# A change to a kernel

A Trainium2 kernel in raw Bass. Each change is traced through the code before it is run; then its result is given, and at the end why.

## The inputs

From the reference program:

~~~python
D_MODEL = 1024
BATCH = 1
SEQ = 512
DEPTH = 1
DEC_BATCH = 8
DEC_SEQ = 1
PAST_LEN = 1024
PAGE_SIZE = 128
N_GROUPS = 3
GROUP_WINDOWS = (128, 512, 2048)
GROUP_DILATIONS = (1, 4, 16)
HEADS_PER_GROUP = 8
HEAD_DIM = 64
ATTN_WIDTH = HEADS_PER_GROUP * HEAD_DIM
QKV_WIDTH = N_GROUPS * ATTN_WIDTH
CONV_CH = D_MODEL
CONV_WIDTH = 31
D_FF = 4 * D_MODEL
BLOCK = 128
IN_WIDTH = 3 * QKV_WIDTH + 2 * CONV_CH + 2 * D_MODEL
EPS = 1e-6
ATTN_SCALE = 1.0 / math.sqrt(HEAD_DIM)
kernel_name = "dilated_swa_conformer_conv_gated_hybrid_step"
_drawn_inputs = setup_inputs
def setup_inputs(seed: int = 0) -> dict:
    key = jax.random.key(seed)
    ks = jax.random.split(key, 24)
    f32 = jnp.float32
    nrm = lambda k, shape, scale: jax.random.normal(k, shape, f32) * scale
    inp = {}
    inp['x_prompt'] = nrm(ks[0], (BATCH, SEQ, D_MODEL), 1.0)
    inp['x_sample'] = nrm(ks[1], (DEC_BATCH, DEC_SEQ, D_MODEL), 1.0)
    for g in range(N_GROUPS):
        lb = min(GROUP_WINDOWS[g], PAST_LEN)
        shape = (DEPTH, DEC_BATCH, lb, HEADS_PER_GROUP, HEAD_DIM)
        inp['cache_k%d' % (g + 1)] = nrm(ks[2 + 2 * g], shape, 1.0)
        inp['cache_v%d' % (g + 1)] = nrm(ks[3 + 2 * g], shape, 1.0)
    inp['state_conv'] = nrm(ks[8], (DEPTH, DEC_BATCH, CONV_WIDTH - 1, CONV_CH), 0.5)
    inp['norm1_g'] = 1.0 + nrm(ks[9], (DEPTH, D_MODEL), 0.05)
    inp['w_in'] = nrm(ks[10], (DEPTH, D_MODEL, IN_WIDTH), D_MODEL ** -0.5)
    inp['q_norm_g'] = 1.0 + nrm(ks[11], (DEPTH, N_GROUPS, HEAD_DIM), 0.05)
    inp['k_norm_g'] = 1.0 + nrm(ks[12], (DEPTH, N_GROUPS, HEAD_DIM), 0.05)
    inp['conv_w'] = nrm(ks[13], (DEPTH, CONV_WIDTH, CONV_CH), CONV_WIDTH ** -0.5)
    inp['conv_b'] = nrm(ks[14], (DEPTH, CONV_CH), 0.01)
    inp['conv_ln_g'] = 1.0 + nrm(ks[15], (DEPTH, CONV_CH), 0.05)
    inp['conv_ln_b'] = nrm(ks[16], (DEPTH, CONV_CH), 0.01)
    inp['w_attn_out'] = nrm(ks[17], (DEPTH, ATTN_WIDTH, D_MODEL), ATTN_WIDTH ** -0.5)
    inp['w_conv_out'] = nrm(ks[18], (DEPTH, CONV_CH, D_MODEL), CONV_CH ** -0.5)
    inp['w_o'] = nrm(ks[19], (DEPTH, D_MODEL, D_MODEL), D_MODEL ** -0.5)
    inp['norm2_g'] = 1.0 + nrm(ks[20], (DEPTH, D_MODEL), 0.05)
    inp['w_ff1'] = nrm(ks[21], (DEPTH, D_MODEL, D_FF), D_MODEL ** -0.5)
    inp['w_ff2'] = nrm(ks[22], (DEPTH, D_FF, D_MODEL), D_FF ** -0.5)
    return inp
def setup_inputs(seed=0):
    import zlib
    import numpy as np
    out = dict(_drawn_inputs(seed))
    spreads = {}
    factors = {'q_norm_g': 8.0, 'conv_b': 8.0, 'conv_ln_g': 2.84, 'conv_ln_b': 8.0}
    for name, (base, spread) in spreads.items():
        noise = np.random.default_rng([zlib.crc32(name.encode()), seed]).standard_normal(out[name].shape)
        drawn = base * np.exp(spread * noise) if base else spread * noise
        out[name] = __import__('jax').numpy.asarray(drawn.astype(out[name].dtype))
    for name, factor in factors.items():
        out[name] = (out[name] * factor).astype(out[name].dtype)
    return out
~~~

## The kernel

This version passes the check below. Parts that the changes do not touch are left out, as marked.

~~~python
from contextlib import ExitStack
import concourse.bass as bass
from concourse import mybir
F32 = mybir.dt.float32
F32R = mybir.dt.float32r
I32 = mybir.dt.int32
ALU = mybir.AluOpType
ACT = mybir.ActivationFunctionType
AX = mybir.AxisListType
P = 128
D = 1024
KT = D // P
TP = 512
NB = TP // P
TS = 8
T = TP + TS
HT = T // 2
G = 3
HEADS = 8
E = 64
AW = HEADS * E
# ... lines 22 to 28 left out
SROWS = (128, 128, 67)
SKEYS = sum(SROWS)
COL_Q, COL_K, COL_V = 0, G * AW, 2 * G * AW
COL_GA = 3 * G * AW
COL_GB = COL_GA + D
COL_GATE_A = COL_GB + D
# ... lines 35 to 44 stand in the diff
GLU_TAPS = 8
SLOT_TAPS = 3
# ... lines 47 to 49 left out
    cuts, at = [], 0
# ... lines 51 to 56 left out
def build_step(nc, x_prompt, x_sample, cache_k1, cache_v1, cache_k2, cache_v2, cache_k3, cache_v3,
# ... lines 58 to 61 left out
    cache_k, cache_v = (cache_k1, cache_k2, cache_k3), (cache_v1, cache_v2, cache_v3)
# ... lines 63 to 67 left out
    with ctx:
        def sem(name):
            return ctx.enter_context(nc.semaphore(name))
        BASE = 16512
# ... lines 72 to 78 left out
        x_high, pos = place("x_high", [P, KT, T], F32R, pos)
        x_low, pos = place("x_low", [P, KT, T], F32R, pos)
# ... lines 81 to 87 left out
        ident, pos = place("ident", [P, P], F32, pos)
        ones, pos = place("ones", [P, P], F32, pos)
        head_ones, pos = place("head_ones", [P, P], F32, pos)
        mask, pos = place("mask", [P, G, TP], F32, pos)
# ... lines 92 to 100 left out
        s_small, pos = place("s_small", [P, 16], F32, pos)
# ... lines 102 to 105 left out
        job_sum, pos = place("job_sum", [P, 2, 4], F32, pos)
        pos = (pos + 31) // 32 * 32
        UW = CW - 1 + T
# ... lines 109 to 111 left out
        attn, pos = place("attn", [P, 4, T], F32, pos)
        QR = pos
        at = QR
        x_tok, at = place("x_tok", [P, 5, D], F32, at)
        gain1, at = place("gain1", [P, D], F32, at)
        junk, at = place("junk", [P, D], F32, at)
        xn_tok, at = place("xn_tok", [P, 2, D], F32, at)
        chan_rows, at = place("chan_rows", [NCV, D], F32, at)
        state_rows, at = place("state_rows", [120, 2, D], F32, at)
        at = QR
        qk, at = place("qk", [P, 6, T], F32, at)
        square, at = place("square", [P, 2, T], F32, at)
        rstd, at = place("rstd", [P, 2, T], F32, at)
        v_feat, at = place("v_feat", [P, G, T], F32, at)
        k_tok, at = place("k_tok", [P, NB, G, P], F32, at)
        v_tok, at = place("v_tok", [P, NB, G, P], F32, at)
        new_tok, at = place("new_tok", [TS, 3, G, P], F32, at)
        probs, at = place("probs", [P, 2, 1280], F32, at)
# ... lines 130 to 135 stand in the diff
        c_high, _ = place("c_high", [P, KT, T], F32R, U0)
        at = QR
        c_low, at = place("c_low", [P, KT, T], F32R, at)
        KB = at
        kbuf, at = place("kbuf", [P, TS, AW], F32, at)
        qbuf, at = place("qbuf", [P, TS, AW], F32, at)
# ... lines 142 to 144 left out
        at = max(at, at2)
        gate_c, at = place("gate_c", [P, KT, T], F32, at)
        h_feat = nc.alloc_sbuf_tensor_at("h_feat", [P, KT, T], F32, offset=BASE + at - 4 * KT * T)
        GA = at
        gate_a, at = place("gate_a", [P, KT, T], F32, at)
        s_score, at = place("s_score", [P, G, TS * HEADS], F32, at)
        s_prob, at = place("s_prob", [TS * HEADS, SKEYS], F32, at)
        s_prob_t, at = place("s_prob_t", [P, G, TS * HEADS], F32, at)
        SMALL = at
        assert at <= 212863 - 64, at
        kbuf2, _ = place("kbuf2", [P, TS, AW], F32, GA)
        at = QR + 4 * T * 5
        ln_sq, at = place("ln_sq", [P, 2, T], F32, at)
        ln_sum, at = place("ln_sum", [P, T], F32, at)
        at = SMALL
        ln_rstd, at = place("ln_rstd", [P, T], F32, at)
        c_sum, at = place("c_sum", [P, T], F32, at)
        state_out, at = place("state_out", [CW - 1 + TS, D], F32, at)
        assert at <= 212863 - 64, at
        o_high = nc.alloc_sbuf_tensor_at("o_high", [P, 4, T], F32R, offset=BASE + U0 + 4 * KT * UW)
        o_low = nc.alloc_sbuf_tensor_at("o_low", [P, 4, T], F32R, offset=BASE + U0 + 4 * KT * UW + 16 * T)
        at = GA
        h_sq, at = place("h_sq", [P, 2, T], F32, at)
        h_ss, at = place("h_ss", [P, T], F32, at)
        h_rs2, at = place("h_rs2", [P, T], F32, at)
        relu, at = place("relu", [P, 2, T], F32, at)
        hid, at = place("hid", [P, 2, T], F32, at)
        assert at <= 212863 - 64, at
        hid_high, at = place("hid_high", [P, 16, T], F32R, U0)
        hid_low, at = place("hid_low", [P, 16, T], F32R, at)
        assert at <= GA - 4 * KT * T, (at, GA)
        y_feat, at = place("y_feat", [P, 2, T], F32, GA + 4 * T * 8)
        y_tok, at = place("y_tok", [P, 2, NB, P], F32, at)
        ys_tok, at = place("ys_tok", [TS, 2, P], F32, at)
        assert at <= 212863 - 64, at
        ps = ctx.enter_context(nc.psum_tensor("ps", [P, 8, 512], F32))
        def pair(n):
# ... lines 182 to 187 stand in the diff
        split_done = sem("split_done")
        unit_done = sem("unit_done")
        tile_free = sem("tile_free")
# ... lines 191 to 217 left out
        tb_free = sem("tb_free")
# ... lines 219 to 224 left out
        exp_done = sem("exp_done")
        sum_done = sem("sum_done")
        rsum_done = sem("rsum_done")
        o_done = sem("o_done")
        o_norm = sem("o_norm")
# ... lines 230 to 234 left out
        centred = sem("centred")
# ... lines 236 to 239 left out
        ln_rs = sem("ln_rs")
        ln_scaled = sem("ln_scaled")
        silu_done = sem("silu_done")
        c_high_done = sem("c_high_done")
# ... lines 244 to 251 stand in the diff
        m_high = sem("m_high")
        m_low = sem("m_low")
        o_high_done = sem("o_high_done")
        o_low_done = sem("o_low_done")
# ... lines 256 to 260 left out
        s_red = sem("s_red")
        s_tr = sem("s_tr")
        s_mx = sem("s_mx")
        s_exp = sem("s_exp")
# ... lines 265 to 267 left out
        s_ptc = sem("s_ptc")
        v_in = [sem("v_in0"), sem("v_in1"), sem("v_in2")]
        vn_in = sem("vn_in")
        s_pv = sem("s_pv")
        s_out = sem("s_out")
# ... lines 273 to 293 left out
        win = w_in[0].rearrange("(k p) n -> p k n", p=P)
# ... lines 295 to 301 left out
        def _(sp):
# ... lines 303 to 305 left out
            def load(a, b, it, src, dst=None):
                sp.wait_ge(split_done, at_(a + 1, b, it))
                sp.dma_start(w_raw[a % 2][:, :, :] if dst is None else dst, src).then_inc(raw_full[a % 2], 16)
# ... lines 309 to 322 left out
            with sp.Fori(1, 4) as it:
                for j in range(4):
                    load(U_GLU + j, 4, it, win[:, :, bass.ds(it * 2 * P + COL_GA + (j % 2) * D + (j // 2) * P, P)])
            with sp.Fori(0, 2) as tt:
# ... lines 327 to 347 stand in the diff
                         w_raw[j][:, :, :].rearrange("p k n -> p (k n)").rearrange("p (k n) -> p k n", k=4))
            with sp.Fori(0, 2) as it:
                for j in range(4):
                    load(U_WO + j, 4, it, wo[:, :, bass.ds(it * 4 * P + j * P, P)])
            for c in range(2):
# ... lines 353 to 356 left out
                with sp.Fori(0, 4) as it:
                    for j in range(4):
                        load(U_FF + 32 * c + 16 + j, 4, it,
                             wf2[2 * c + j % 2][:, :, bass.ds(it * 2 * P + (j // 2) * P, P)])
            sp.wait_ge(copies, 16 * 48)
            sp.wait_ge(new_rows, 16 * 7)
# ... lines 363 to 368 stand in the diff
            def cnt(per_t, n):
                return at_(per_t * t2 + n, 2 * per_t, tt)
            tb = [0]
            def bank():
                n = tb[0]
                tb[0] += 1
# ... lines 375 to 385 stand in the diff
                    mm = pe.matmul(ps[:, bank(), 0:HT], head_ones[:, :], square[:, i % 2, h * HT:(h + 1) * HT], start=True, stop=True)
# ... lines 387 to 392 left out
            def new_transposes(srcs):
                nb = bank()
                for g in range(G):
                    mm = pe.transpose(ps[0:TS, nb, g * P:(g + 1) * P], srcs[:, g, TP:T], ident[:, :])
# ... lines 397 to 409 stand in the diff
                return [(0, kb) for kb in range(max(b - 1, 0), b + 1)] + [(g, kb) for g in (1, 2) for kb in range(b + 1)]
            tbp = [0]
            def attend(j):
                hh = j // 4
                bl = blocks(j)
                groups = [bl[i:i + 4] for i in range(0, len(bl), 4)]
                pe.wait_ge(exp_done, cnt(8, j + 1))
                def turn(gi):
                    nb = bank()
                    for n in range(len(groups[gi])):
                        c0 = (4 * gi + n) * P
                        mm = pe.transpose(ps[:, nb, n * P:(n + 1) * P], probs[:, j % 2, c0:c0 + P], ident[:, :])
                    mm.then_inc(tb_full, 1)
# ... lines 423 to 437 stand in the diff
                project(i)
# ... lines 439 to 447 left out
            pe.wait_ge(v_done, cnt(3, 2))
            score(0)
            kv_transposes(v_feat[:, 0, :])
# ... lines 451 to 463 stand in the diff
            nb = bank()
            for b in range(NB):
                mm = pe.transpose(ps[:, nb, b * P:(b + 1) * P], o_tok[:, b, :], ident[:, :])
            mm.then_inc(tb_full, 1)
# ... lines 468 to 482 stand in the diff
                    for n, (w, x) in enumerate(((wh, high), (wh, low), (wl, high))):
                        for h in range(2):
                            mm = pe.matmul(out[:, h, :], w[:, k, n0:n0 + P], x[:, k0 + k, h * HT:(h + 1) * HT],
                                           start=(first and k == 0 and n == 0), stop=(last and k == nk - 1 and n == 2))
                return mm
# ... lines 488 to 521 left out
            def tile(n, b, it):
                pe.wait_ge(tile_free, at_(n + 1, b, it))
                return pair(n % 2)
            for j in range(8):
# ... lines 526 to 537 left out
                if j == 4:
                    pe.wait_ge(csq_sum, KT)
                    pe.wait_ge(ut_copied, 1)
# ... lines 541 to 560 stand in the diff
                for b in range(TS):
                    for ct in range(4):
                        mm = pe.matmul(ps[:, 6, (ct * TS + b) * 2:(ct * TS + b) * 2 + 2],
                                       vbuf[0:n, b, ct * P:(ct + 1) * P], s_prob_t[0:n, g, b * 8 + 2 * ct:b * 8 + 2 * ct + 2],
# ... lines 565 to 572 stand in the diff
                        n = SROWS[g]
# ... lines 574 to 590 stand in the diff
            pe.wait_ge(s_out, 2)
# ... lines 592 to 597 left out
            for k in range(KT):
                mm = pe.transpose(ps[:, 7, k * TS:(k + 1) * TS], x_tok2[0:TS, NB, k * P:(k + 1) * P], ident[0:TS, 0:TS])
# ... lines 600 to 610 stand in the diff
                             ready=(lambda k: pe.wait_ge(hn_low, k + 1)) if j == 0 else None).then_inc(unit_done, 1)
# ... lines 612 to 620 left out
                def ff2(it, peeled=False):
                    for j in range(4):
# ... lines 623 to 625 left out
                        mm = unit(base + 16 + j, 4, it, out, hid_high, hid_low, k0=8 * (j % 2), first=(j % 2 == 0), last=(j % 2 == 1),
                                  ready=(lambda k: pe.wait_ge(hid_lo, 16 * c + 8 * (j % 2) + k + 1)) if n == 0 else None)
# ... lines 628 to 654 left out
        def ln_silu(act, k):
            act.wait_ge(ln_scaled, k + 1)
            act.activation(conv[:, k, :], conv[:, k, :], ACT.Silu, scale=chan[:, k, C_LNG:C_LNG + 1],
                           bias=chan[:, k, C_LNB:C_LNB + 1]).then_inc(silu_done, 1)
            act.wait_ge(silu_done, k + 1)
            act.activation(c_high[:, k, :], conv[:, k, :], ACT.Copy).then_inc(c_high_done, 1)
        def act_pair(act, cast, done, tt, t2):
# ... lines 662 to 668 stand in the diff
                tb[0] += 1
                act.wait_ge(tb_full, cnt(TB_PER_T, n + 1))
# ... lines 671 to 674 left out
            def root(i):
                tb[0] += 2
                act.wait_ge(tb_full, cnt(TB_PER_T, tb[0]))
                act.activation(halves(rstd[:, i % 2, :]), ps[:, 6:8, 0:HT], ACT.Ln, scale=1.0 / E, bias=eps_col[:, :]).then_inc(tb_free, 2)
                act.wait_ge(tb_free, cnt(TB_PER_T, tb[0] + 2))
# ... lines 680 to 686 stand in the diff
                    act.activation(halves(v_feat[:, i - 6, :]), pair(i % 3), ACT.Copy).then_inc(v_done, 1)
                if 1 <= i <= 6:
                    if i >= 3:
                        act.wait_ge(norm_done, cnt(6, i - 2))
# ... lines 691 to 700 left out
            copy_bank(new_tok[:, 2, :, :], TS, G * P, True).then_inc(tb_free, 1)
            def exponent(j):
                b = j % 4
                act.wait_ge(max_done, cnt(8, j + 1))
# ... lines 705 to 711 stand in the diff
            exponent(0)
            for j in range(8):
                b = j % 4
                n = (min(b, 1) + 1) + 2 * (b + 1)
                for c0 in range(0, n, 4):
                    m = min(4, n - c0)
# ... lines 718 to 723 stand in the diff
        def _(act):
            def cast(a, b, it):
                act.wait_ge(raw_full[a % 2], at_(16 * (a // 2 + 1), 8 * b, it))
                act.wait_ge(unit_done, at_(a + 1, b, it))
                act.activation(w_high[a % 2][:, :, :], w_raw[a % 2][:, :, :], ACT.Copy).then_inc(cast_done, 1)
            def done(a, b, it):
                act.wait_ge(unit_done, at_(a + 1 + 2, b, it))
# ... lines 731 to 767 left out
            for j in range(8):
# ... lines 769 to 781 left out
                act.activation(halves(gate_c[:, j, :]), pair(j % 2), ACT.Sigmoid).then_inc(tile_free, 1)
                if j in (1, 2):
                    for k in range(4 * (j - 1), 4 * j):
# ... lines 785 to 812 stand in the diff
                    for c in range(2):
                        n = 2 * j + c
                        act.wait_ge(merged, at_(n + 1, 4, it))
                        act.activation(c_high[:, bass.ds(it * 4 + n, 1), :], gate_a[:, bass.ds(it * 4 + n, 1), :], ACT.Copy).then_inc(m_high, 1)
            for k in range(KT):
                act.wait_ge(xt_full, k + 1)
                act.activation(x_feat[:, k, 0:TP], ps[:, 4 + k % 3, :], ACT.Copy).then_inc(xt_copied, 1)
            act.wait_ge(xt_full, KT + 1)
            act.activation(x_feat[:, :, TP:T], ps[:, 7, 0:KT * TS].rearrange("p (k c) -> p k c", k=KT), ACT.Copy).then_inc(xt_copied, 1)
# ... lines 822 to 842 stand in the diff
                if c == 0:
                    with act.Fori(0, 4) as it:
# ... lines 845 to 878 left out
        def sample_scores(dve, g):
            n = SROWS[g]
            dve.wait_ge(kq_done, g + 1)
            kb = (kbuf, kbuf2, kbuf)[g]
            dve.tensor_reduce(s_score[0:n, g, :], kb[0:n, :, :].rearrange("p b (h e) -> p (b h) e", e=E), AX.X, ALU.add).then_inc(s_red, 1)
        def dve_pair(dve, split, tt, t2):
            def cnt(per_t, n):
                return at_(per_t * t2 + n, 2 * per_t, tt)
# ... lines 887 to 895 left out
            def norm(i):
                dve.wait_ge(rs_done, cnt(6, i + 1))
# ... lines 898 to 915 stand in the diff
            def finish(j):
                dve.wait_ge(exp_done, cnt(8, j + 1))
                dve.tensor_reduce(job_sum[:, j % 2, 3:4], job_sum[:, j % 2, 0:3], AX.X, ALU.add).then_inc(sum_done, 1)
                dve.wait_ge(sum_done, cnt(8, j + 1))
# ... lines 920 to 926 stand in the diff
                if j + 1 < 8:
# ... lines 928 to 933 stand in the diff
                dve.wait_ge(cast_done, at_(a + 1, b, it))
                dve.tensor_tensor(w_low[a % 2][:, :, :], w_raw[a % 2][:, :, :], w_high[a % 2][:, :, :].bitcast(F32),
                                  ALU.subtract).then_inc(split_done, 1)
            def done(a, b, it):
                dve.wait_ge(unit_done, at_(a + 1 + 2, b, it))
# ... lines 939 to 944 stand in the diff
            dve.wait_ge(x_sq, 5)
            dve.wait_ge(dve_c, 1)
            dve.tensor_scalar(x_rstd[:, :], x_ss[:, :], 1.0 / D, EPS, ALU.mult, ALU.add).then_inc(x_var, 1)
# ... lines 948 to 1010 left out
            for j in range(8):
                split(U_CGATE + j + 2, 0, 0)
                if j in (1, 2):
# ... lines 1014 to 1019 stand in the diff
                    for k in range(4 * (j - 4), 4 * (j - 3)):
                        dve.tensor_tensor(conv[:, k, :], conv[:, k, :], ln_rstd[:, :], ALU.mult).then_inc(ln_scaled, 1)
                if j == 6:
                    for k in range(KT):
                        c_part(dve, k)
            for j in range(8):
# ... lines 1026 to 1058 stand in the diff
                    done(U_AOUT + j, 2, it)
                    for c in range(2):
                        n = 2 * j + c
# ... lines 1062 to 1068 stand in the diff
                        dve.wait_ge(m_high, at_(n + 1, 4, it))
                        dve.tensor_tensor(c_low[:, bass.ds(it * 4 + n, 1), :], gate_a[:, bass.ds(it * 4 + n, 1), :],
                                          c_high[:, bass.ds(it * 4 + n, 1), :].bitcast(F32), ALU.subtract).then_inc(m_low, 1)
            with dve.Fori(0, 2) as it:
                for j in range(4):
                    split(U_WO + j + 2, 4, it)
                    done(U_WO + j, 4, it)
                    dve.wait_ge(xt_copied, KT + 1)
# ... lines 1077 to 1083 stand in the diff
                                             x_high[:, n, :].bitcast(F32).rearrange("p o c -> p (o c)"), ALU.mult, ALU.subtract).then_inc(hn_low, 1)
            for c in range(2):
                base = U_FF + 32 * c
                def ff1(b, it):
                    for j in range(4):
# ... lines 1089 to 1099 left out
                        dve.tensor_tensor(hid_low[:, n, :].rearrange("p o c -> p (o c)"), hid[:, j % 2, :],
                                          hid_high[:, n, :].bitcast(F32).rearrange("p o c -> p (o c)"), ALU.subtract).then_inc(hid_lo, 1)
                if c == 0:
# ... lines 1103 to 1109 stand in the diff
                            split(base + 16 + j + 2, 4, it)
                            if j % 2:
# ... lines 1112 to 1124 left out
        def _(pool):
# ... lines 1126 to 1149 left out
            for half in range(2):
                hp = slice(half * E, (half + 1) * E)
# ... lines 1152 to 1154 left out
            with pool.Fori(0, 4) as t:
                col = bass.ds(t * P, P)
                pool.wait_ge(tb_free, t * TB_PER_T + 21 + 2)
                for src, dst in ((k_tok, pk), (v_tok, pv)):
                    pool.dma_start(rows(dst[0])[0][:, col], src[:, NB - 1, 0, :]).then_inc(kv_stored, 16)
                    for g in (1, 2):
# ... lines 1161 to 1166 stand in the diff
            pool.wait_ge(tap_done, 8 * CW)
            pool.wait_ge(sconv, 5)
# ... lines 1169 to 1174 left out
            def cache_tile(src, g):
                a = rows(src[g])
                if g == 0:
                    return a.rearrange("b r c -> r b c")
                d = DIL[g]
                return a.rearrange("b (r d) c -> r d b c", d=d)[:, 0, :, :]
# ... lines 1181 to 1217 left out
                pool.dma_start(rows(sv[g])[:, at_row, :], vrow[:, g, :]).then_inc(new_rows, 16)
            products(1)
# ... lines 1220 to 1233 stand in the diff
            for k in range(KT):
                pool.wait_ge(hsq_done, k + 1)
# ... lines 1236 to 1247 left out
def at_(a, b=0, it=0):
    return a + b * it if b else a
# ... lines 1250 to 1273 left out
~~~

## The check

Each version is built for the chip and then run in the instruction-level simulator with its race detector on. The run must end, and the outputs must be finite and agree with the reference within bounds. A version can fail by a data race, a semaphore race, a deadlock, NaN or inf, wrong values, a read of memory that it has not written, or a refusal by the build. The simulator fills memory that was never written with NaN and refuses most reads of bytes that still belong to an earlier tile. The race detector takes semaphore waits and drains, with what follows from them, as order. Queue order serves between TensorE's matmuls and transposes, except in the row-tile case below; on another engine it does not order a compute instruction's write after an earlier compute instruction's read, whatever the distance. It also counts as data races, when nothing orders them, two engines on one PSUM bank and 32-partition quadrant, reads included; two matmuls from different row tiles of one tiling mode into one bank and quadrant; and two Pool instructions in which different Q7 cores both read or both write the same 16 partitions, the cores being counted from each operand's start partition. A wait on an engine's compute instruction covers its earlier compute instructions. Most reads of SBUF or PSUM bytes last written under another tensor's name are refused, padding included.

## Change 1, to the kernel above

~~~diff
--- before.py
+++ after.py
@@ -35,10 +35,10 @@
 COL_GATE_C = COL_GATE_A + D
 U_GLU = 0
 U_QKV = U_GLU + 16
-U_CGATE = U_QKV + 36
+PER_T = 9 + 2
+U_CGATE = U_QKV + 4 * PER_T
 U_COUT = U_CGATE + 8
-U_AGATE = U_COUT + 8
-U_AOUT = U_AGATE + 8
+U_AOUT = U_COUT + 8
 U_WO = U_AOUT + 4
 U_FF = U_WO + 8
 UNITS = U_FF + 64
@@ -130,6 +130,7 @@
         probs_t, at = place("probs_t", [P, 2, 1280], F32, at)
         o_tok, at = place("o_tok", [P, NB, P], F32, at)
         glu_sig, at = place("glu_sig", [P, 2, T], F32, at)
+        gate_stage = glu_sig
         GEND = at
         state, at = place("state", [P, KT, TS, CW - 1], F32, at)
         assert at <= 212863 - 64, at
@@ -182,6 +183,7 @@
             return ps[:, 2 * n:2 * n + 2, 0:HT]
         def halves(a):
             return a.rearrange("p (h c) -> p h c", h=2)
+        gate_rows = nc.dram_tensor("gate_rows", [P, KT, T], F32).ap()
         scratch = nc.dram_tensor("new_qkv", [3, TS, G, AW], F32).ap()
         raw_full = [sem("raw_full0"), sem("raw_full1")]
         cast_done = sem("cast_done")
@@ -244,8 +246,9 @@
         c_low_done = sem("c_low_done")
         ut_done = sem("ut_done")
         ut_copied = sem("ut_copied")
-        cgate_done = sem("cgate_done")
-        cbranch = sem("cbranch")
+        gate_copied = sem("gate_copied")
+        gates_stored = sem("gates_stored")
+        gates_in = sem("gates_in")
         agate_done = sem("agate_done")
         abranch = sem("abranch")
         merged = sem("merged")
@@ -327,21 +330,21 @@
                 for t2 in range(2):
                     for i in range(9):
                         col = (i // G) * G * AW + (i % G) * AW + t2 * P
-                        load(U_QKV + 9 * t2 + i, 18, tt, win[:, :, bass.ds(tt * 2 * P + col, P)])
+                        load(U_QKV + PER_T * t2 + i, 2 * PER_T, tt, win[:, :, bass.ds(tt * 2 * P + col, P)])
                         if i < 8:
                             copy_rows(i // 4, i // 2 % 2, tt * 4 + 2 * t2 + i % 2)
                         else:
                             copy_rows(2, 1, tt * 4 + 2 * t2)
                             copy_rows(2, 1, tt * 4 + 2 * t2 + 1)
+                    for i in range(2):
+                        load(U_QKV + PER_T * t2 + 9 + i, 2 * PER_T, tt,
+                             win[:, :, bass.ds(tt * 4 * P + COL_GATE_A + (2 * t2 + i) * P, P)])
             with sp.Fori(0, 2) as it:
                 for j in range(4):
                     load(U_CGATE + j, 4, it, win[:, :, bass.ds(it * 4 * P + COL_GATE_C + j * P, P)])
             with sp.Fori(0, 2) as it:
                 for j in range(4):
                     load(U_COUT + j, 4, it, wco[:, :, bass.ds(it * 4 * P + j * P, P)])
-            with sp.Fori(0, 2) as it:
-                for j in range(4):
-                    load(U_AGATE + j, 4, it, win[:, :, bass.ds(it * 4 * P + COL_GATE_A + j * P, P)])
             with sp.Fori(0, 2) as it:
                 for j in range(2):
                     load(U_AOUT + j, 2, it, wao[:, :, bass.ds(it * 4 * P + j * 2 * P, 2 * P)],
@@ -363,6 +366,7 @@
             sp.wait_ge(conv_out, 16 * 2)
             sp.wait_ge(kv_stored, 16 * 6 * 4)
             sp.wait_ge(new_stored, 16 * 3 * 4)
+            sp.wait_ge(gates_stored, 16 * 4)
             for slot in range(2):
                 sp.wait_ge(y_out[slot], 16 * 2 * 4)
         def qkv_pair(pe, unit, tt, t2):
@@ -375,11 +379,20 @@
                 pe.wait_ge(tb_free, cnt(TB_PER_T, n + 1))
                 return 6 + n % 2
             def project(i):
-                if i < 3:
+                if i < 2:
                     pe.wait_ge(o_norm, cnt(8, 2))
+                elif i == 2:
+                    pe.wait_ge(gate_copied, cnt(2, 2))
                 else:
                     pe.wait_ge(norm_done, cnt(6, i - 2))
-                unit(U_QKV + 9 * t2 + i, 18, tt, pair(i % 3), x_high, x_low).then_inc(unit_done, 1)
+                unit(U_QKV + PER_T * t2 + i, 2 * PER_T, tt, pair(i % 3), x_high, x_low).then_inc(unit_done, 1)
+            def gate_part(j, second):
+                k = 2 * (j % 4) + second
+                if k == 0:
+                    pe.wait_ge(gate_copied, cnt(2, j // 4 + 2))
+                mm = unit(U_QKV + PER_T * t2 + 9 + j // 4, 2 * PER_T, tt, pair(2), x_high, x_low, part=k)
+                if k == KT - 1:
+                    mm.then_inc(unit_done, 1)
             def sums(i):
                 pe.wait_ge(sq_done, cnt(6, i + 1))
                 for h in range(2):
@@ -397,13 +410,13 @@
                 mm.then_inc(tb_full, 1)
             def score(j):
                 hh, b = j // 4, j % 4
-                s = 3 * (j % 2)
                 hp = slice(hh * E, (hh + 1) * E)
-                pe.wait_ge(o_norm, cnt(8, j + 1))
+                if j:
+                    pe.wait_ge(exp_done, cnt(8, j))
                 for g in range(G):
                     k0 = (max(b - 1, 0) if g == 0 else 0) * P
                     n = (b + 1) * P - k0
-                    mm = pe.matmul(ps[:, s + g, 512 - n:512], qk[hp, g, b * P:(b + 1) * P], qk[hp, 3 + g, k0:k0 + n], start=True, stop=True)
+                    mm = pe.matmul(ps[:, g, 512 - n:512], qk[hp, g, b * P:(b + 1) * P], qk[hp, 3 + g, k0:k0 + n], start=True, stop=True)
                 mm.then_inc(scores, 1)
             def blocks(j):
                 b = j % 4
@@ -423,15 +436,21 @@
                 base = tb[0]
                 for gi in range(min(2, len(groups))):
                     turn(gi)
+                gate_part(j, 0)
+                pe.wait_ge(o_norm, cnt(8, j + 1))
                 for gi in range(len(groups)):
                     pe.wait_ge(tb_free, cnt(TB_PER_T, base + gi + 1 + 2))
                     if gi + 2 < len(groups):
                         turn(gi + 2)
                     for n, (g, kb) in enumerate(groups[gi]):
                         c0 = (4 * gi + n) * P
-                        mm = pe.matmul(ps[:, 3 * (j % 2), 0:E], probs_t[:, j % 2, c0:c0 + P], v_tok[:, kb, g, hh * E:(hh + 1) * E],
+                        mm = pe.matmul(ps[:, 3, (j % 2) * E:(j % 2 + 1) * E], probs_t[:, j % 2, c0:c0 + P], v_tok[:, kb, g, hh * E:(hh + 1) * E],
                                        start=(gi == 0 and n == 0), stop=(4 * gi + n == len(bl) - 1))
+                    if gi == 0 and len(groups) > 1:
+                        gate_part(j, 1)
                 mm.then_inc(o_done, 1)
+                if len(groups) == 1:
+                    gate_part(j, 1)
             for i in range(8):
                 if i == 2:
                     pe.wait_ge(u_done, 8 + 2)
@@ -451,13 +470,12 @@
             kv_transposes(v_feat[:, 1, :])
             new_transposes(qk[:, 0:G, :])
             pe.wait_ge(v_done, cnt(3, 3))
-            score(1)
             kv_transposes(v_feat[:, 2, :])
             new_transposes(qk[:, G:2 * G, :])
             new_transposes(v_feat[:, :, :])
             pe.wait_ge(tb_free, cnt(TB_PER_T, 19 + 2))
             for j in range(8):
-                if 1 <= j < 7:
+                if j < 7:
                     score(j + 1)
                 attend(j)
             pe.wait_ge(o_norm, cnt(8, 8 + 2))
@@ -468,15 +486,16 @@
             assert tb[0] == TB_PER_T, tb
         @block.tensor
         def _(pe):
-            def unit(a, b, it, out, high, low, ready=None, k0=0, first=True, last=True, cols=None):
-                pe.wait_ge(split_done, at_(a + 1 + 2, b, it))
+            def unit(a, b, it, out, high, low, ready=None, k0=0, first=True, last=True, cols=None, part=None):
+                if not part:
+                    pe.wait_ge(split_done, at_(a + 1 + 2, b, it))
                 wh, wl = w_high[a % 2], w_low[a % 2]
                 nk = KT
                 if cols is not None:
                     nk = 4
                     wh = wh[:, :, :].rearrange("p k n -> p (k n)").rearrange("p (k n) -> p k n", k=4)
                     wl = wl[:, :, :].rearrange("p k n -> p (k n)").rearrange("p (k n) -> p k n", k=4)
-                for k in range(nk):
+                for k in (range(nk) if part is None else (part,)):
                     if ready is not None:
                         ready(k)
                     n0 = 0 if cols is None else cols
@@ -541,20 +560,9 @@
                     for h in range(2):
                         mm = pe.matmul(ps[:, 6 + h, 0:HT], ones[:, :], ln_sum[:, h * HT:(h + 1) * HT], start=True, stop=True)
                     mm.then_inc(var_done, 1)
-            for j in range(8):
-                unit(U_COUT + j, 0, 0, tile(8 + j, 0, 0), c_high, c_low,
-                     ready=(lambda k: pe.wait_ge(c_low_done, k + 1)) if j == 0 else None).then_inc(unit_done, 1)
-            pe.wait_ge(s_red, 3)
-            pe.wait_ge(centred, KT)
-            at = 0
-            for g in range(G):
-                n = SROWS[g]
-                mm = pe.transpose(ps[0:64, 4, at:at + n], s_score[0:n, g, :], ident[0:n, 0:n])
-                at += n
-            mm.then_inc(s_tr, 1)
             def sample_values(g):
                 n = SROWS[g]
-                vbuf = (kbuf, qbuf, kbuf)[g]
+                vbuf = (kbuf2, qbuf, kbuf)[g]
                 pe.wait_ge(v_in[g], 16)
                 if g == 2:
                     pe.wait_ge(vn_in, 16)
@@ -565,8 +573,18 @@
                                        start=(g == 0 and b == 0 and ct == 0), stop=(g == 2), skip_group_check=True)
                 mm.then_inc(s_pv, 1)
             for j in range(8):
-                unit(U_AGATE + j, 0, 0, tile(16 + j, 0, 0), x_high, x_low).then_inc(unit_done, 1)
-                if j == 1:
+                unit(U_COUT + j, 0, 0, tile(8 + j, 0, 0), c_high, c_low,
+                     ready=(lambda k: pe.wait_ge(c_low_done, k + 1)) if j == 0 else None).then_inc(unit_done, 1)
+                if j == 5:
+                    pe.wait_ge(s_red, 3)
+                    pe.wait_ge(centred, KT)
+                    at = 0
+                    for g in range(G):
+                        n = SROWS[g]
+                        mm = pe.transpose(ps[0:64, 4, at:at + n], s_score[0:n, g, :], ident[0:n, 0:n])
+                        at += n
+                    mm.then_inc(s_tr, 1)
+                if j == 6:
                     pe.wait_ge(s_pn, 1)
                     at = 0
                     for g in range(G):
@@ -574,17 +592,14 @@
                         mm = pe.transpose(ps[0:n, 5, g * 64:(g + 1) * 64], s_prob[:, at:at + n], ident[0:64, 0:64])
                         at += n
                     mm.then_inc(s_ptr, 1)
-                if j == 3:
-                    pe.wait_ge(s_ptc, 2)
-                    pe.wait_ge(ln_rs, 1)
-                    sample_values(0)
-                    sample_values(1)
-                if j == 6:
-                    sample_values(2)
+            pe.wait_ge(s_ptc, 2)
+            pe.wait_ge(ln_rs, 1)
+            for g in range(G):
+                sample_values(g)
             with pe.Fori(0, 2) as it:
                 for j in range(2):
                     for c in range(2):
-                        mm = unit(U_AOUT + j, 2, it, tile(24 + 2 * j + c, 4, it), o_high, o_low, cols=c * P,
+                        mm = unit(U_AOUT + j, 2, it, tile(16 + 2 * j + c, 4, it), o_high, o_low, cols=c * P,
                                   ready=(lambda k: pe.wait_ge(o_low_done, 2)) if j == 0 and c == 0 else None)
                     mm.then_inc(unit_done, 1)
             pe.wait_ge(x2_in, 32)
@@ -600,11 +615,11 @@
             mm.then_inc(xt_full, 1)
             with pe.Fori(0, 2) as it:
                 for j in range(4):
-                    unit(U_WO + j, 4, it, tile(32 + j, 4, it), c_high, c_low,
+                    unit(U_WO + j, 4, it, tile(24 + j, 4, it), c_high, c_low,
                          ready=(lambda k: pe.wait_ge(m_low, k + 1)) if j == 0 else None).then_inc(unit_done, 1)
             for c in range(2):
                 base = U_FF + 32 * c
-                tiles = 40 + 24 * c
+                tiles = 32 + 24 * c
                 if c == 0:
                     for j in range(4):
                         unit(base + j, 0, 0, tile(tiles + j, 0, 0), x_high, x_low,
@@ -662,7 +677,7 @@
             def cnt(per_t, n):
                 return at_(per_t * t2 + n, 2 * per_t, tt)
             def next_cast(i):
-                cast(U_QKV + 9 * t2 + i + 2, 18, tt)
+                cast(U_QKV + PER_T * t2 + i + 2, 2 * PER_T, tt)
             tb = [0]
             def copy_bank(dst, np_, ncols, view=None):
                 n = tb[0]
@@ -680,7 +695,7 @@
                 act.activation(rstd[:, i % 2, :], rstd[:, i % 2, :], ACT.Exp, scale=-0.5).then_inc(rs_done, 1)
             for i in range(9):
                 next_cast(i)
-                done(U_QKV + 9 * t2 + i, 18, tt)
+                done(U_QKV + PER_T * t2 + i, 2 * PER_T, tt)
                 if i < 6:
                     act.activation(halves(square[:, i % 2, :]), pair(i % 3), ACT.Square).then_inc(sq_done, 1)
                 else:
@@ -705,7 +720,7 @@
                 at = 0
                 for g in range(G):
                     n = (min(b, 1) + 1 if g == 0 else b + 1) * P
-                    a = act.activation(probs[:, j % 2, at:at + n], ps[:, 3 * (j % 2) + g, 512 - n:512], ACT.Exp,
+                    a = act.activation(probs[:, j % 2, at:at + n], ps[:, g, 512 - n:512], ACT.Exp,
                                        bias=job_max[:, j % 2, 3:4], accum_out=job_sum[:, j % 2, g:g + 1])
                     at += n
                 a.then_inc(exp_done, 1)
@@ -718,6 +733,9 @@
                     copy_bank(probs_t[:, j % 2, c0 * P:(c0 + m) * P], P, m * P).then_inc(tb_free, 1)
                 if j + 1 < 8:
                     exponent(j + 1)
+                if j % 4 == 3:
+                    next_cast(9 + j // 4)
+                    act.activation(halves(gate_stage[:, j // 4, :]), pair(2), ACT.Copy).then_inc(gate_copied, 1)
             copy_bank(attn[:, bass.ds(tt * 2 + t2, 1), 0:TP].rearrange("p o c -> p (o c)"), P, 512).then_inc(tb_free, 1)
             assert tb[0] == TB_PER_T, tb
         @block.scalar
@@ -785,28 +803,27 @@
                         ln_square(k)
             for j in range(8):
                 cast(U_COUT + j + 2, 0, 0)
-            act.wait_ge(c_low_done, KT)
-            act.activation(o_high[:, :, 0:TP], attn[:, :, 0:TP], ACT.Copy).then_inc(o_high_done, 1)
-            act.wait_ge(s_mx, 2)
-            act.activation(s_prob[:, :], ps[0:64, 4, 0:SKEYS], ACT.Exp, bias=s_small[0:64, 5:6],
-                           accum_out=s_small[0:64, 6:7]).then_inc(s_exp, 1)
-            act.wait_ge(tile_free, 16 + 2)
-            for j in range(8):
-                cast(U_AGATE + j + 2, 0, 0)
-                if j == 2:
+                if j == 1:
+                    act.wait_ge(c_low_done, KT)
+                    act.activation(o_high[:, :, 0:TP], attn[:, :, 0:TP], ACT.Copy).then_inc(o_high_done, 1)
+                if j == 5:
+                    act.wait_ge(s_mx, 2)
+                    act.activation(s_prob[:, :], ps[0:64, 4, 0:SKEYS], ACT.Exp, bias=s_small[0:64, 5:6],
+                                   accum_out=s_small[0:64, 6:7]).then_inc(s_exp, 1)
+                if j == 6:
                     act.wait_ge(s_ptr, 1)
                     act.activation(s_prob_t[:, 0:2, :], ps[:, 5, 0:128].rearrange("p (g c) -> p g c", g=2), ACT.Copy).then_inc(s_ptc, 1)
                     act.activation(s_prob_t[0:SROWS[2], 2, :], ps[0:SROWS[2], 5, 128:192], ACT.Copy).then_inc(s_ptc, 1)
-                done(U_AGATE + j, 0, 0)
-                act.activation(halves(gate_a[:, j, :]), pair(j % 2), ACT.Sigmoid).then_inc(tile_free, 1)
-                if j == 6:
-                    act.wait_ge(s_pv, 3)
-                    for hh in range(2):
-                        hp = slice(hh * E, (hh + 1) * E)
-                        act.activation(attn[hp, :, TP:T], ps[hp, 6, 0:64].rearrange("p (t b h) -> p t b h", t=4, h=2)[:, :, :, hh],
-                                       ACT.Copy).then_inc(s_out, 1)
-                    act.wait_ge(s_out, 2)
-                    act.activation(o_high[:, :, TP:T], attn[:, :, TP:T], ACT.Copy).then_inc(o_high_done, 1)
+            act.wait_ge(s_pv, 3)
+            for hh in range(2):
+                hp = slice(hh * E, (hh + 1) * E)
+                act.activation(attn[hp, :, TP:T], ps[hp, 6, 0:64].rearrange("p (t b h) -> p t b h", t=4, h=2)[:, :, :, hh],
+                               ACT.Copy).then_inc(s_out, 1)
+            act.wait_ge(s_out, 2)
+            act.activation(o_high[:, :, TP:T], attn[:, :, TP:T], ACT.Copy).then_inc(o_high_done, 1)
+            act.wait_ge(gates_in, 16)
+            for k in range(0, KT, 2):
+                act.activation(gate_a[:, k:k + 2, :], gate_a[:, k:k + 2, :], ACT.Sigmoid).then_inc(agate_done, 2)
             with act.Fori(0, 2) as it:
                 for j in range(2):
                     cast(U_AOUT + j + 2, 2, it)
@@ -822,21 +839,21 @@
             with act.Fori(0, 2) as it:
                 for j in range(4):
                     cast(U_WO + j + 2, 4, it)
-                    act.wait_ge(tile_free, at_(32 + j + 1 + 2, 4, it))
+                    act.wait_ge(tile_free, at_(24 + j + 1 + 2, 4, it))
                     act.wait_ge(hss_sum, at_(j + 1, 4, it))
                     act.activation(h_sq[:, j % 2, :], h_feat[:, bass.ds(it * 4 + j, 1), :].rearrange("p o c -> p (o c)"), ACT.Square).then_inc(hsq_done, 1)
                     act.activation(x_high[:, bass.ds(it * 4 + j, 1), :], h_feat[:, bass.ds(it * 4 + j, 1), :], ACT.Copy,
                                    scale=chan[:, bass.ds(it * 4 + j, 1), C_N2:C_N2 + 1].rearrange("p o c -> p (o c)")).then_inc(hn_high, 1)
             for c in range(2):
                 base = U_FF + 32 * c
-                act.wait_ge(tile_free, 40 + 24 * c + 2)
+                act.wait_ge(tile_free, 32 + 24 * c + 2)
                 with act.Fori(0, 4) as it:
                     for j in range(4):
                         cast(base + j + 2, 4, it)
                         done(base + j, 4, it)
                         act.wait_ge(hid_done, at_(16 * c + j + 1, 4, it))
                         act.activation(halves(relu[:, j % 2, :]), pair(j % 2), ACT.Relu).then_inc(tile_free, 1)
-                        act.wait_ge(tile_free, at_(40 + 24 * c + j + 1 + 2, 4, it))
+                        act.wait_ge(tile_free, at_(32 + 24 * c + j + 1 + 2, 4, it))
                         act.activation(relu[:, j % 2, :], relu[:, j % 2, :], ACT.Square).then_inc(rsq_done, 1)
                         act.wait_ge(hid_done, at_(16 * c + j + 1 + 2, 4, it))
                         act.activation(hid_high[:, bass.ds(it * 4 + j, 1), :], hid[:, j % 2, :].rearrange("p (o c) -> p o c", o=1), ACT.Copy).then_inc(hid_hi, 1)
@@ -898,18 +915,17 @@
                 dve.scalar_tensor_tensor(halves(qk[:, i, :]), pair(i % 3), qk_gain[:, i:i + 1], halves(rstd[:, i % 2, :]),
                                          ALU.mult, ALU.mult).then_inc(norm_done, 1)
             for i in range(9):
-                split(U_QKV + 9 * t2 + i + 2, 18, tt)
+                split(U_QKV + PER_T * t2 + i + 2, 2 * PER_T, tt)
                 if 1 <= i <= 6:
                     norm(i - 1)
                 taps(i)
             def maximum(j):
                 b = j % 4
-                s = 3 * (j % 2)
                 dve.wait_ge(scores, cnt(8, j + 1))
-                dve.memset(job_sum[:, j % 2, :], 0.0)
+                dve.memset(job_sum[:, j % 2, 0:3], 0.0)
                 for g in range(G):
                     n = (min(b, 1) + 1 if g == 0 else b + 1) * P
-                    dve.tensor_tensor_reduce(ps[:, s + g, 512 - n:512], ps[:, s + g, 512 - n:512], mask[:, g, 512 - n:512], 1.0,
+                    dve.tensor_tensor_reduce(ps[:, g, 512 - n:512], ps[:, g, 512 - n:512], mask[:, g, 512 - n:512], 1.0,
                                              LOWEST, ALU.add, ALU.max, job_max[:, j % 2, g:g + 1]).then_inc(masked, 1)
                 dve.wait_ge(masked, cnt(24, 3 * j + 3))
                 dve.tensor_reduce(job_max[:, j % 2, 3:4], job_max[:, j % 2, 0:3], AX.X, ALU.max, negate=True).then_inc(max_done, 1)
@@ -920,7 +936,7 @@
                 dve.reciprocal(job_sum[:, j % 2, 3:4], job_sum[:, j % 2, 3:4]).then_inc(rsum_done, 1)
                 dve.wait_ge(rsum_done, cnt(8, j + 1))
                 dve.wait_ge(o_done, cnt(8, j + 1))
-                dve.tensor_scalar(o_tok[:, j % 4, (j // 4) * E:(j // 4 + 1) * E], ps[:, 3 * (j % 2), 0:E], job_sum[:, j % 2, 3:4],
+                dve.tensor_scalar(o_tok[:, j % 4, (j // 4) * E:(j // 4 + 1) * E], ps[:, 3, (j % 2) * E:(j % 2 + 1) * E], job_sum[:, j % 2, 3:4],
                                   None, ALU.mult).then_inc(o_norm, 1)
             maximum(0)
             for j in range(8):
@@ -928,6 +944,8 @@
                     maximum(j + 1)
                 taps(9 + j)
                 finish(j)
+                if j % 4 == 3:
+                    split(U_QKV + PER_T * t2 + 9 + j // 4 + 2, 2 * PER_T, tt)
         @block.vector
         def _(dve):
             def split(a, b, it):
@@ -939,6 +957,7 @@
             for i, (s, n) in enumerate(((split_done, 2), (unit_done, 2), (tile_free, 2), (tb_free, 2),
                                         (o_norm, 2), (u_done, 2), (y_copied, 2), (rows_free, 1))):
                 dve.memset(credit[:, i:i + 1], 0.0).then_inc(s, n)
+            dve.memset(s_small[:, 3:4], 0.0).then_inc(gate_copied, 2)
             dve.memset(s_small[:, 0:1], 0.0).then_inc(hid_done, 2)
             dve.memset(s_small[:, 1:2], 0.0).then_inc(hss_sum, 2)
             dve.memset(x_ss[:, :], 1.0).then_inc(dve_c, 1)
@@ -1014,6 +1033,8 @@
                     dve.wait_ge(mean_done, 1)
                     for k in range(4 * (j - 1), 4 * j):
                         dve.tensor_tensor(halves(conv[:, k, :]), halves(conv[:, k, :]), ps[:, 4:6, 0:HT], ALU.subtract).then_inc(centred, 1)
+                if j == 3:
+                    sample_scores(dve, 0)
                 if j == 4:
                     dve.wait_ge(ln_rs, 1)
                 if j in (4, 5):
@@ -1026,33 +1047,26 @@
                 if j == 0:
                     dve.wait_ge(tile_free, 8 + 2)
                 split(U_COUT + j + 2, 0, 0)
-                if j == 0:
-                    sample_scores(dve, 0)
-                if j == 1:
-                    sample_scores(dve, 1)
-                if j == 6:
-                    sample_scores(dve, 2)
                 done(U_COUT + j, 0, 0)
                 gc = halves(gate_c[:, j, :])
                 dve.tensor_tensor(gc, pair(j % 2), gc, ALU.mult).then_inc(tile_free, 1)
-            dve.wait_ge(s_tr, 1)
-            dve.reduce_max(s_small[0:64, 4:5], ps[0:64, 4, 0:SKEYS], AX.X).then_inc(s_mx, 1)
-            dve.wait_ge(s_mx, 1)
-            dve.tensor_scalar(s_small[0:64, 5:6], s_small[0:64, 4:5], -1.0, None, ALU.mult).then_inc(s_mx, 1)
-            for j in range(8):
-                split(U_AGATE + j + 2, 0, 0)
-                if j == 0:
+                if j in (0, 3):
+                    sample_scores(dve, 1 + j // 3)
+                if j == 2:
+                    dve.wait_ge(o_high_done, 1)
+                    dve.tensor_tensor(o_low[:, :, 0:TP], attn[:, :, 0:TP], o_high[:, :, 0:TP].bitcast(F32), ALU.subtract).then_inc(o_low_done, 1)
+                if j == 5:
+                    dve.wait_ge(s_tr, 1)
+                    dve.reduce_max(s_small[0:64, 4:5], ps[0:64, 4, 0:SKEYS], AX.X).then_inc(s_mx, 1)
+                    dve.wait_ge(s_mx, 1)
+                    dve.tensor_scalar(s_small[0:64, 5:6], s_small[0:64, 4:5], -1.0, None, ALU.mult).then_inc(s_mx, 1)
                     dve.wait_ge(s_exp, 1)
                     dve.reciprocal(s_small[0:64, 7:8], s_small[0:64, 6:7]).then_inc(s_rs, 1)
                     dve.wait_ge(s_rs, 1)
                     dve.tensor_scalar(s_prob[:, :], s_prob[:, :], s_small[0:64, 7:8], None, ALU.mult).then_inc(s_pn, 1)
-                if j == 2:
-                    dve.wait_ge(o_high_done, 1)
-                    dve.tensor_tensor(o_low[:, :, 0:TP], attn[:, :, 0:TP], o_high[:, :, 0:TP].bitcast(F32), ALU.subtract).then_inc(o_low_done, 1)
-                if j == 6:
-                    dve.wait_ge(o_high_done, 2)
-                    dve.tensor_tensor(o_low[:, :, TP:T], attn[:, :, TP:T], o_high[:, :, TP:T].bitcast(F32), ALU.subtract).then_inc(o_low_done, 1)
-            dve.wait_ge(tile_free, 24 + 2)
+            dve.wait_ge(o_high_done, 2)
+            dve.tensor_tensor(o_low[:, :, TP:T], attn[:, :, TP:T], o_high[:, :, TP:T].bitcast(F32), ALU.subtract).then_inc(o_low_done, 1)
+            dve.wait_ge(agate_done, KT)
             with dve.Fori(0, 2) as it:
                 for j in range(2):
                     split(U_AOUT + j + 2, 2, it)
@@ -1062,7 +1076,7 @@
                         ga3 = gate_a[:, bass.ds(it * 4 + n, 1), :]
                         ga = halves(ga3.rearrange("p o c -> p (o c)"))
                         dve.tensor_tensor(ga, pair(c), ga, ALU.mult).then_inc(tile_free, 1)
-                        dve.wait_ge(tile_free, at_(24 + n + 1 + 2, 4, it))
+                        dve.wait_ge(tile_free, at_(16 + n + 1 + 2, 4, it))
                         dve.tensor_tensor(ga3, ga3, gate_c[:, bass.ds(it * 4 + n, 1), :], ALU.add).then_inc(merged, 1)
                     for c in range(2):
                         n = 2 * j + c
@@ -1077,7 +1091,7 @@
                     n = bass.ds(it * 4 + j, 1)
                     dve.tensor_tensor(halves(h_feat[:, n, :].rearrange("p o c -> p (o c)")), pair(j % 2),
                                       halves(x_feat[:, n, :].rearrange("p o c -> p (o c)")), ALU.add).then_inc(tile_free, 1)
-                    dve.wait_ge(tile_free, at_(32 + j + 1 + 2, 4, it))
+                    dve.wait_ge(tile_free, at_(24 + j + 1 + 2, 4, it))
                     dve.wait_ge(hn_high, at_(j + 1, 4, it))
                     dve.scalar_tensor_tensor(x_low[:, n, :].rearrange("p o c -> p (o c)"), h_feat[:, n, :].rearrange("p o c -> p (o c)"),
                                              chan[:, n, C_N2:C_N2 + 1].rearrange("p o c -> p (o c)"),
@@ -1103,7 +1117,7 @@
                     ff1(0, 0)
                 with dve.Fori(1 - c, 4) as it:
                     ff1(4, it)
-                dve.wait_ge(tile_free, 56 + 24 * c + 2)
+                dve.wait_ge(tile_free, 48 + 24 * c + 2)
                 if c == 0:
                     with dve.Fori(0, 4) as it:
                         for j in range(4):
@@ -1161,6 +1175,9 @@
                         pool.dma_start(rows(dst[g])[0].rearrange("(b p) c -> p b c", p=P)[:, :, col], src[:, :, g, :]).then_inc(kv_stored, 16)
                 for n in range(3):
                     pool.dma_start(scratch[n][:, :, col], new_tok[:, n, :, :]).then_inc(new_stored, 16)
+                pool.wait_ge(gate_copied, 2 * t + 4)
+                pool.dma_start(gate_rows[:, bass.ds(t * 2, 2), :], gate_stage[:, :, :]).then_inc(gates_stored, 16)
+                pool.wait_ge(gates_stored, 16 * t + 16)
                 pool.wait_ge(kv_stored, 96 * t + 96)
                 pool.wait_ge(new_stored, 48 * t + 48)
                 pool.tensor_tensor(pool_mark[:, :], eps_col[:, :], eps_col[:, :], ALU.mult).then_inc(rows_free, 1)
@@ -1220,14 +1237,16 @@
             pool.wait_ge(kq_done, 2)
             pool.wait_ge(s_red, 1)
             load_keys(2)
+            pool.wait_ge(s_red, 2)
+            pool.dma_start(kbuf2[:, :, :], cache_tile(cache_v, 0)).then_inc(v_in[0], 16)
             products(2)
-            pool.wait_ge(s_red, 3)
-            pool.dma_start(kbuf[:, :, :], cache_tile(cache_v, 0)).then_inc(v_in[0], 16)
             pool.wait_ge(kq_done, 3)
             pool.dma_start(qbuf[:, :, :], cache_tile(cache_v, 1)).then_inc(v_in[1], 16)
-            pool.wait_ge(s_pv, 1)
+            pool.wait_ge(s_red, 3)
             pool.dma_start(kbuf[0:64, :, :], cache_tile(cache_v, 2)).then_inc(v_in[2], 16)
             pool.dma_start(kbuf[64:67, :, :], vrow.rearrange("b g c -> g b c")).then_inc(vn_in, 16)
+            pool.wait_ge(s_pv, 1)
+            pool.dma_start(gate_a[:, :, :], gate_rows).then_inc(gates_in, 16)
             pool.wait_ge(s_pv, 3)
             pool.dma_start(x_tok2[:, 0:NB, :], x_prompt[0].rearrange("(b p) d -> p b d", p=P)).then_inc(x2_in, 16)
             pool.dma_start(x_tok2[0:TS, NB, :], x_sample.rearrange("b s d -> (b s) d")).then_inc(x2_in, 16)
~~~

### Trace

1. Hunks in order.
 - Constants: `PER_T = 9 + 2`; U_QKV 16, U_CGATE 60, U_COUT 68, U_AOUT 76.
 - `gate_stage = glu_sig`; DRAM `gate_rows`; semaphores `gate_copied`, `gates_stored`, `gates_in`.
 - SP: gate-A weights are loaded inside the QKV loop; the final wait adds `gates_stored` 64.
 - PE pair: `gate_part` in banks 4-5, scores single-buffered in banks 0-2, PV output in two column halves of bank 3.
 - PE main: partial `unit`, AGATE loop gone, sample work moved into and after COUT, tile numbers minus 8.
 - ACT: banks in `exponent`, stage copies, sample steps moved, sigmoids of `gate_a`.
 - DVE: banks in `maximum` and `finish`, extra splits, credit 2 for `gate_copied`, sample steps moved.
 - Pool: stage stores, V0 into `kbuf2`, gate reload into `gate_a`.

2. Unit numbering. Old total up to AOUT: 16+36+8+8+8 = 76. New: 16+44+8+8 = 76. Column for t=2tt+t2, part i is (4tt+2t2+i)·P, and the store uses `bass.ds(t * 2, 2)`, so slot 2t+i = 4tt+2t2+i. The indices agree. Raw parity: the trip stride is 22, even, so `a % 2` holds over tt; `8 * b` = 176 = 16·11 per raw slot.

3. Could the cast/split pipeline jam? `next_cast(8)` feeds gate unit 10. At j=3, `next_cast(9)` casts unit 11, which needs unit 9 finished under the credit of 2; unit 9 ends in `gate_part(3, 1)`, which needs the probs_t copies of j=3, earlier on ACT. `split` at j=3 follows `finish(3)`; ACT reaches that cast after `exponent(4)`, which needs `maximum(4)`, before `finish(3)` on DVE. `if not part:` makes part 0 and None wait for the split; later parts are behind part 0 on PE. No cycle appears in these lines.

4. `gate_copied` starts at 2 and rises by 2 per t. `project(2)` waits for 2t+2, all previous copies; `gate_part` at j=0 waits 2t+2 and at j=4 waits 2t+3, after the j=3 copy. Bank pair 4-5 is also used by `project(8)`, whose ACT copy is covered by `pe.wait_ge(v_done, cnt(3, 3))` before any `attend`. The gate banks are ordered.

5. Scores, banks 0-2. `score(j+1)` waits `exp_done` 8t+j+1, meaning `exp(j)` is complete. Exp follows `max_done`, which follows the DVE masking of those banks. `score(0)` follows `v_done` 2 for pairs 0 and 1, and the earlier norms were waited for by `project`. One buffer is enough for the scores.

6. PV, bank 3. Writer on PE: `pe.matmul(ps[:, 3, (j % 2) * E:...` after `pe.wait_ge(o_norm, cnt(8, j + 1))`. Reader on DVE, in `finish`: `ps[:, 3, (j % 2) * E:...` then `o_norm` plus 1. Does the wait for job j cover the read of job j-1?
 - `o_norm` is credited with 2 by `(o_norm, 2)`. At t=0, after finishes 0..m it holds 2+m+1.
 - j=0: waits 1, holds 2. Nothing pending.
 - j=1: waits 2, holds 2 before any finish. It passes with `finish(0)` not yet done.
 - j=4: waits 5 = 2+3, so finishes 0, 1, 2 are done; `finish(3)` need not be.
 - j=7: waits 8, finishes 0..5 only.
 So the wait secures `finish(j-2)`. That protects the same column half, since (j-2)%2 = j%2, but not the other half of the same bank.

7. Does another chain put `finish(j-1)` before PV(j)?
 - DVE runs `maximum(j)`, `taps`, then `finish(j-1)`: the loop calls `maximum(j + 1)` before `finish(j)`.
 - `attend(j)` waits `exp_done` for job j. Exp(j) waits `max_done` of j, which DVE signals before `finish(j-1)`. No cover.
 - `tb_free` is raised by ACT copies of `probs_t` for job j, issued after `exponent(j)` and before `exponent(j+1)`. The printed copy loop takes its data from PE transposes. `exponent(j+1)`, which would follow `maximum(j+1)` and thus `finish(j-1)`, comes too late.
 - `score(j+1)` waits only `exp_done` of job j.
 - `gate_part(j, 0)` waits only on ACT's gate copies and the split; at j=1 it adds no wait at all (k=2).
 Lines 671-674 of `copy_bank` are left out; they belong to a generic ACT copy. The printed `o_norm` waits are those of `project`, `attend` and the tail.

8. The conflict itself. At j=1 PE may write bank 3 columns 64-127 on all 128 partitions while DVE `finish(0)` reads bank 3 columns 0-63 on all 128 partitions. The PSUM page of the Trainium skill says two engines in one bank and 32-partition quadrant collide even at disjoint columns, and that guarding must be by bank and quadrant. The previous layout used `3 * (j % 2)`, banks 0 and 3 alternately, so a lag of two was enough there; the single bank makes it insufficient. The `start` flag of PV(j) clears only bits, and PV(j-1) has stopped, so the data of the other half survive; the fault is the access conflict.

9. `gate_stage`. ACT writes slot 0 at j=3 and slot 1 at j=7; Pool stores after `gate_copied` 2t+4 and waits `gates_stored` 16t+16 before `rows_free`. The ACT wait on `rows_free` is in left-out lines, so reuse at t+1 cannot be read off directly. After t=3, whether `gate_c` overlays the stage depends on left-out lines 142-144; no finding is drawn.

10. `kbuf2` and `gate_a`. V0 goes into `kbuf2` after `s_red` 2, once DVE has reduced group 1 from it. PE `sample_values(0)` reads it and raises `s_pv`; Pool then reloads `gate_a` after `s_pv` 1, over all KT·T, and ACT waits `gates_in` 16. The `gate_rows` stores were awaited on Pool in every trip, 4 of 4, and together cover 8 slots. `agate_done` reaches 4·2 = 8 = KT before DVE multiplies. `qbuf` is refilled after `kq_done` 3 and `kbuf` after `s_red` 3. These close.

11. COUT sample path. Transposes into bank 4 at j=5 wait `s_red` 3; DVE makes that reduction after its COUT j=3 tile, and PE needs no later DVE step to get there. Bank 5 at j=6 waits `s_pn`, raised in DVE's j=5 block after `s_exp`, which ACT gives after its j=5 cast. No cycle.

12. Weighing. The bank-3 pair in steps 6 to 8 lacks order in every t and for every j from 1 to 7, and is met first at t=0, j=1. No deadlock or bad operand shows before it. The detector counts order rather than luck of timing, so the forecast is a data race on a PSUM bank; the chief doubt is an ordering wait in left-out lines.

Verdict before the run: it fails with a data race (chance of passing: 6 in 100).

### Result

The version failed with a data race.

~~~text
PsumBankConflict: PSUM bank conflict (core 0): PE WRITE(ps) and the earlier DVE READ(ps) both use PSUM bank 3, partitions 0-31, and nothing orders them: the earlier instruction is DVE instruction #191 and engine PE is only synchronized with DVE instructions through #185.
Prior Instruction I-8197 : DVE TensorScalarPtr wait:S[o_done]>=R[DVE_tmp_8119] out=[dt.float32@o_tok_92_set:[[512, 128], [1, 64]]] in=[dt.float32@ps_set+1536:[[4096, 128], [1, 64]], dt.float32@job_sum_73_set+3:[[8, 128], [1, 1]]] op0=AluOpType.mult reverse0=False op1=AluOpType.bypass reverse1=False apply_transpose=False is_tensor_scalar_addr=False is_scalar_tensor_tensor=False is_tensor_tensor_scan=False negate_second_output=False  update:S[o_norm]++1
Current Instruction I-1850 :  PE Matmult wait:S[tb_free]>=R[PE_tmp_1847] out=[dt.float32@ps_set+1600:[[4096, 128], [1, 64]]] in=[dt.float32@v_tok_88_set:[[1536, 128], [1, 64]], dt.float32@probs_t_91_set+1280:[[2560, 128], [1, 128]]] start_tensor_calc=True stop_tensor_calc=False tile_size=(128, 128) tile_position=(0, 0) 
~~~

## Trying a fix

Step 7 already found it: the PE write at `ps_set+1600` is `PV(1)`, bank 3 column 64, and DVE instruction #191, reading `ps_set+1536`, is `finish(0)`. The `o_norm` wait needs the count of `finish(j-1)`, `j + 2` with the credit of 2; `project` and the tail already count fully.

~~~diff
--- before.py
+++ after.py
@@ -438,5 +438,5 @@
                     turn(gi)
                 gate_part(j, 0)
-                pe.wait_ge(o_norm, cnt(8, j + 1))
+                pe.wait_ge(o_norm, cnt(8, j + 2))
                 for gi in range(len(groups)):
                     pe.wait_ge(tb_free, cnt(TB_PER_T, base + gi + 1 + 2))
~~~

With the credit of 2, the count 8t+j+2 covers every finish up to `finish(j-1)`, so all reads of bank 3 precede PV(j). That finish needs `o_done` of job j-1 and `maximum(j)`, whose scores PE issues before `attend(j-1)`; no cycle follows, nor through the cast and split at j = 3. Semaphore totals stay. What remains is a hidden second fault: reuse of `gate_stage`, or an overlay of `gate_a`, resting on left-out lines. A pass is likely. Chance of passing: 76 in 100.

The patched version passed the check.

The run confirms that with `cnt(8, j + 2)` nothing in this kernel trips the check; the patched version was not run on a chip. The patch cures the fault and keeps the change. It gives up the overlap of PV(j) with `finish(j-1)`; `gate_part(j, 0)` still stands before the wait. The `gate_stage` and `gate_a` risks in the forecast rested on left-out lines, and the check met no fault there.

## Why change 1 failed

The deciding rule is in the PSUM page of the Trainium skill and in the message: conflicts go by bank and 32-partition quadrant, not by column. Before the change PV used banks 0 and 3 alternately, `ps[:, 3 * (j % 2), 0:E]`, so a wait that secured only `finish(j-2)` was enough. That wait stood in `score(j)`. Since `score(j + 1)` came before `attend(j)`, PE had also waited for `finish(j-1)` before PV(j) for j from 1 to 6, and only j = 7 rested on the two banks. The change moved the wait into `attend(j)` with the same count `j + 1`, and that cover went with it. On a chip, overlap would raise `PSUM_COLLISION` and mostly give wrong reads, by that page. Whether the two overlap in time there is not run.

The trace in hindsight. Steps 6 to 8 decided it: the credit arithmetic of `o_norm`, the DVE order of `maximum(j + 1)` before `finish(j)`, and the collision rule at disjoint columns. The message confirms the pair that step 8 named.

Step 9 left the `rows_free` wait and the overlay of `gate_c` open because those lines are left out. The failing run stopped before settling them, but the patched version keeps those parts and passes, so the check meets no fault there. That says nothing of a chip. The trace named no second fault, and the passing run showed none.

To carry over. When outputs that alternated between two PSUM banks are packed into column halves of one bank, recount the semaphore waits, credits included: before each write, some wait or chain of waits must cover every earlier access that another engine made to either half in the same quadrants, since engines collide by bank and quadrant.
